# A change to a kernel

A Trainium2 kernel in raw Bass. Each change is traced through the code before it is run; then its result is given, and at the end why.

## The inputs

From the reference program:

~~~python
D_MODEL = 1024
BATCH = 1
SEQ = 512
DEPTH = 2
HEAD_DIM = 64
Q_BLOCK = 128
EPS = 1e-6
NEG_INF = -1e30
A_HEADS = 8
A_PATTERNS = ((128, 1), (512, 4), (2048, 16))
B_HEADS = 4
B_DK = 64
B_DV = 128
B_GATE_RANK = 16
B_GATE_TAU = 16.0
B_CHUNK = 64
C_HEADS = 8
C_KV_HEADS = 2
C_WINDOW = 128
D_HEADS = 8
D_Q_RANK = 384
D_KV_RANK = 256
D_NOPE = 64
D_ROPE = 32
D_V = 64
ROPE_BASE = 10000.0
D_FF = -(-8 * D_MODEL // (3 * 256)) * 256
L0_IN_SIZES = (A_HEADS * HEAD_DIM, A_HEADS * HEAD_DIM, A_HEADS * HEAD_DIM,
               B_HEADS * B_DK, B_HEADS * B_DK, B_HEADS * B_DV, B_HEADS * B_DV, B_GATE_RANK)
L0_IN = sum(L0_IN_SIZES)
L0_MIX = A_HEADS * HEAD_DIM + B_HEADS * B_DV
L1_IN_SIZES = (C_HEADS * HEAD_DIM, C_KV_HEADS * HEAD_DIM, C_KV_HEADS * HEAD_DIM,
               D_Q_RANK, D_KV_RANK, D_ROPE)
L1_IN = sum(L1_IN_SIZES)
L1_MIX = C_HEADS * HEAD_DIM + D_HEADS * D_V
N_EVEN = (DEPTH + 1) // 2
N_ODD = DEPTH // 2
GRID_W = 64
CTX_LEN = 256
N_MIXERS = 2
def setup_inputs(seed=0):
    out = dict(first_inputs(seed))
    for name, value in second_inputs(seed + 1).items():
        if name != "x":
            out[name + "_2"] = value
    return out
def setup_inputs(seed=0):
    import zlib
    import numpy as np
    out = dict(_drawn_inputs(seed))
    spreads = {}
    factors = {'norm_ffn_post': 3.097,
     'gla_norm': 3.304,
     'mla_q_norm': 8.0,
     'mla_kv_norm': 7.469,
     'ctx_2': 2.899,
     'c_ctx_2': 3.631,
     'norm1_g_2': 2.757,
     'norm2_g_2': 3.103,
     'ga_b_in_2': 8.0,
     'ga_ln_g_2': 8.0,
     'ga_ln_b_2': 8.0,
     'ga_b_s_2': 5.233,
     'ga_b_out_2': 8.0,
     'rw_w1_2': 8.0,
     'rw_w2_2': 8.0,
     'rw_a0_2': 3.274,
     'rw_a1_2': 6.447,
     'rw_a2_2': 6.36,
     'rw_k_k_2': 172.128,
     'rw_k_a_2': 2.945,
     'rw_ln_g_2': 6.78,
     'rw_ln_b_2': 62.059,
     'moe_b_grp_2': 8.0,
     'moe_b_exp_2': 8.0,
     'swa_sinks': 24.155}
    for name, (base, spread) in spreads.items():
        noise = np.random.default_rng([zlib.crc32(name.encode()), seed]).standard_normal(out[name].shape)
        drawn = base * np.exp(spread * noise) if base else spread * noise
        out[name] = jnp.asarray(drawn.astype(out[name].dtype))
    for name, factor in factors.items():
        out[name] = (out[name] * factor).astype(out[name].dtype)
    return out
~~~

## The kernel

This version passes the check below. Parts that the changes do not touch are left out, as marked.

~~~python
import math
from contextlib import ExitStack
import numpy as np
import concourse.bass as bass
from concourse import mybir
F32 = mybir.dt.float32
F32R = mybir.dt.float32r
I32 = mybir.dt.int32
ACT = mybir.ActivationFunctionType
ALU = mybir.AluOpType
AX = mybir.AxisListType
P = 128
D = 1024
# ... lines 14 to 16 left out
KD = D // P
NT = SEQ // P
# ... lines 19 to 23 left out
    def __init__(self, nc, name):
        self.nc, self.name = nc, name
    def __enter__(self):
        self.stack = ExitStack()
        self.sems = []
        return self
    def sb(self, name, shape, dt=F32):
        return self.stack.enter_context(self.nc.sbuf_tensor(f"{self.name}_{name}", shape, dt))
    def ps(self, name, shape, dt=F32):
        return self.stack.enter_context(self.nc.psum_tensor(f"{self.name}_{name}", shape, dt))
    def sem(self, name):
        s = self.nc.alloc_semaphore(f"{self.name}_{name}")
        self.sems.append(s)
        return s
# ... lines 38 to 50 left out
    def __init__(self, eng, sem, base=0):
        self.eng, self.sem, self.base, self.n = eng, sem, base, 0
# ... lines 53 to 61 left out
    for _ in range(n):
# ... lines 63 to 164 left out
                        mm = nc.tensor.matmul(view(g), const["ones"][0:1, 0:aw], bias, start=False, stop=True)
# ... lines 166 to 183 left out
    def __init__(self, nc, name, mem, w, ring, side=None):
        width = w.shape[1]
        sides = {"side": side} if side else {}
        self.sources = [w[k * P:(k + 1) * P, :] for k in range(ring)]
        self.tiles = [mem.enter_context(nc.sbuf_tensor(f"{name}_w{b}", [P, width], F32, **sides)) for b in range(ring)]
        self.sems = [nc.alloc_semaphore(f"{name}_loaded{b}") for b in range(ring)]
    def load(self, sp):
        for dst, src, done in zip(self.tiles, self.sources, self.sems):
            sp.dma_start(dst[:], src).then_inc(done, 16)
def project_split(nc, name, S, idle, hT, n_tok, jobs, parts=None, aside=None, fetch=None, shift=None, ring=4, ahead=None, stored=None):
# ... lines 194 to 197 left out
        w_hi, w_lo = ([st.sb(f"w_{n}{u}", [P, BANK], F32R) for u in range(2)] for n in ("hi", "lo"))
        x_hi, x_lo = ([st.sb(f"x_{n}{u}", [P, hT.shape[2]], F32R) for u in range(2)] for n in ("hi", "lo"))
        banks = [st.ps(f"bank{b}", [P, BANK]) for b in range(8)]
        loaded = ahead.sems if ahead else [st.sem(f"loaded{b}") for b in range(RAW)]
# ... lines 202 to 361 left out
def norm_transpose(nc, name, S, tiles, hT, cols=None, rows=None, h_dram=None, scaled=True, lo=None):
    T = len(tiles)
    width = tiles[0].shape[1]
    kd = width // P
# ... lines 366 to 401 left out
        G = T * halves
# ... lines 403 to 486 left out
    far, extra = np.where(seen, delta, BIG).astype(f), np.where(seen, np.log(np.maximum(count, 1)) * 8.0, 0.0).astype(f)
# ... lines 488 to 495 left out
    def __init__(self, nc, name, pairs, first):
        self.pairs, self.first = pairs, first
        self.sem = nc.alloc_semaphore(name + "_loaded")
# ... lines 499 to 530 left out
        cum, mid, last = st.sb("cum", [P, SEQ]), st.sb("mid", [P, SEQ]), st.sb("last", [P, SEQ])
# ... lines 532 to 818 left out
    def __init__(self, nc, name, mem, w_gate_up):
        self.nc, self.source = nc, w_gate_up[0:1].rearrange("a p g k f -> (a p) g k f")
        self.w = mem.enter_context(nc.sbuf_tensor(name + "_w", [P, 2, KD, P], F32, side="right"))
        self.hi, self.lo = (mem.enter_context(nc.sbuf_tensor(f"{name}_w_{n}0", [P, 2, KD, P], F32R, side="right")) for n in ("hi", "lo"))
        self.loaded, self.hi_made = nc.alloc_semaphore(name + "_w_loaded"), nc.alloc_semaphore(name + "_w_hi_made")
# ... lines 824 to 847 left out
        acc_hi, acc_lo = (st.sb(f"ada_{n}", [P, 2, AC], F32R) for n in ("hi", "lo"))
        ones = st.sb("ones", [P, Q], F32R)
# ... lines 850 to 855 left out
        loaded, hi_made, lo_made = st.sem("loaded"), st.sem("hi_made"), st.sem("lo_made")
# ... lines 857 to 1044 left out
    half = D_ROPE // 2
# ... lines 1046 to 1059 left out
    TURN, KPE, QN, KN, X0, X1, V = range(7)
# ... lines 1061 to 1324 left out
        loaded = st.sem("loaded")
# ... lines 1326 to 1331 left out
def project_bridge(nc, name, S, hT, w, post_row, x_tiles, dest=None, gain_row=None, lo=None, first=None, late=None, cols=None, ctx=(), ctx_rows=None, ahead=None, following=None):
    KT = w.shape[0] // P
    RAW, TAIL = len(ahead.tiles) if ahead else 3, 4
    RING = TAIL + 1
    T = len(x_tiles)
    with Stage(nc, name) as st:
        raw = ahead.tiles if ahead else [st.sb(f"w{b}", [P, D]) for b in range(RAW)]
        w_hi, w_lo = ([st.sb(f"w_{n}{u}", [P, D], F32R) for u in range(RING)] for n in ("hi", "lo"))
        x_hi, x_lo = ([st.sb(f"x_{n}{u}", [P, SEQ], F32R) for u in range(RING)] for n in ("hi", "lo"))
# ... lines 1341 to 1346 left out
        loaded = ahead.sems if ahead else [st.sem(f"loaded{b}") for b in range(RAW)]
        rows_loaded = st.sem("rows_loaded")
# ... lines 1349 to 1353 left out
        half = [slice(0, BANK), slice(BANK, D)]
# ... lines 1355 to 1555 left out
    T = len(x_tiles)
# ... lines 1557 to 1620 left out
def first_block(nc, S, a, x_tiles, c_tiles, hT_all, mods, first_rows, after):
# ... lines 1622 to 1629 left out
        def sb(n, shape):
            return mem.enter_context(nc.sbuf_tensor(n, shape, F32))
# ... lines 1632 to 1664 left out
        def sb(n, shape):
            return mem.enter_context(nc.sbuf_tensor(n, shape, F32))
# ... lines 1667 to 1684 left out
    with ExitStack() as mem:
        with mo_memory, ExitStack() as pair:
            hi, lo = (pair.enter_context(nc.sbuf_tensor(f"f1_h_{n}", [P, KD, SEQ], F32R, side="right")) for n in ("hi", "lo"))
            first = FirstUnit(nc, "f1u", pair, a["ffn_w_gate_up"][1])
# ... lines 1689 to 1694 left out
        S.gmi_memory, S.gmi_rows = after, RowsAhead(nc, "gmi_rows", after, a["ga_w_in_2"][:, 0:BANK], 3, "right")
# ... lines 1696 to 1712 left out
    q_cols, half = np.arange(8 * HQ).reshape(8, HQ), D_ROPE // 2
# ... lines 1714 to 1723 left out
E_GROUPS, E_PER, N_EXP, HID = 4, 8, 32, 512
# ... lines 1725 to 1729 left out
def gate_project(nc, name, S, uT, v, stats, ln_cols, ws, offset, ws_loaded, w_out, tiles, streams, gate_rows, R, H):
    gain, shift = ln_cols
    T, G = len(tiles), 3
    KT = w_out.shape[0] // P
    RAW, TAIL = 3, 2
    RING = TAIL + 1
# ... lines 1736 to 1738 left out
    with Stage(nc, name) as st:
        raw = [st.sb(f"w{b}", [P, BANK]) for b in range(RAW)]
        w_hi, w_lo = ([st.sb(f"w_{n}{u}", [P, D], F32R) for u in range(RING)] for n in ("hi", "lo"))
        x_hi, x_lo = ([st.sb(f"x_{n}{u}", [P, W], F32R) for u in range(RING)] for n in ("hi", "lo"))
# ... lines 1743 to 1747 left out
        loaded = [st.sem(f"loaded{b}") for b in range(RAW)]
# ... lines 1749 to 1756 left out
        half = [slice(0, BANK), slice(BANK, D)]
        gates = [v[:, 0, 0:D], v[:, 0, D:2 * D]]
        xn = [v[:, 1, 0:D], v[:, 1, D:2 * D], v[:, 2, 0:D], v[:, 3, 0:D], v[:, 3, D:2 * D], v[:, 4, 0:D]]
        xT = [x.rearrange("p (k n) -> p k n", n=P) for x in (v[:, 2, D:2 * D], v[:, 4, D:2 * D], v[:, 5, 0:D])]
# ... lines 1761 to 2033 left out
SPILL_PAIRS = (12, 8)
BASE_PAIRS = N_EXP // 2
RING = 6
def route(nc, name, S, H, T, spill_pairs, prefill):
# ... lines 2038 to 2040 left out
    with Stage(nc, name) as st:
        def sb(n, shape, dt=F32):
            return st.sb(n, shape, dt)
        logits, weight = H.logits, H.weight
        columns = 1 + H.streams
        rank4, rank8, before, tokens, evens, steps_of, base, spill = (H.consts[n] for n in ("rank4", "rank8", "before", "tokens", "evens", "steps", "base", "spill"))
# ... lines 2047 to 2052 left out
        first = sb("first", [P, T])
        diff, ediff, den, share = sb("diff", [P, T]), sb("ediff", [P, T]), sb("den", [P, T]), sb("share", [P, T])
        E = [sb(f"E{n}", [P, T, 4, 8]) for n in range(2)]
        both, ahead = sb("both", [P, T, N_EXP]), sb("ahead", [P, T + 1, N_EXP])
        over = sb("over", [P, N_EXP, M])
        counts, blocks, ends, starts = sb("counts", [P, N_EXP]), sb("blocks", [P, N_EXP]), sb("ends", [P, N_EXP]), sb("starts", [P, N_EXP])
        place, late, picked = sb("place", [P, T, N_EXP]), sb("late", [P, T, N_EXP]), sb("picked", [P, T, N_EXP])
# ... lines 2060 to 2076 left out
        with st.block() as block:
# ... lines 2078 to 2083 left out
            def _(pool):
# ... lines 2085 to 2087 left out
                for n in range(2):
                    for w in range(H.streams):
                        of = slice(0, min(NT, T)) if w == 0 else slice(NT, T)
# ... lines 2091 to 2199 left out
def slot_source(s, e, w_gu, w_d):
    if s < KD // 2:
        return w_gu[bass.ds(e, 1), :, 2 * s:2 * s + 2].rearrange("a p k g f -> (a p) k (g f)")
    d = s - KD // 2
    return w_d[bass.ds(e, 1), :, 2 * d:2 * d + 2].rearrange("a p k f -> (a p) k f")
class RoutedRows:
    def __init__(self, nc, name, a, layer, mods, streams, memory):
        at = 0
        def take(n):
            nonlocal at
            at += n
            return memory[:, at - n:at]
        self.gain = take(D)
        self.scale, self.shift = [take(D) for _ in range(streams)], [take(D) for _ in range(streams)]
        self.w_route = take(KD * 36).rearrange("p (k c) -> p k c", c=36)
        self.bias = take(36)
        self.nc = nc
        self.fetched, self.made = nc.alloc_semaphore(name + "_rows_fetched"), nc.alloc_semaphore(name + "_rows_made")
        self.fetch = [(self.gain, a["norm2_g_2"][layer].partition_broadcast(P))]
        for w in range(streams):
            self.fetch.append((self.scale[w], mods[w, 4 * D:5 * D].partition_broadcast(P)))
            self.fetch.append((self.shift[w], mods[w, 3 * D:4 * D].partition_broadcast(P)))
        self.fetch.append((self.w_route, a["moe_w_route_2"][layer][:, 0:36].rearrange("(k p) c -> p k c", p=P)))
        self.fetch.append((self.bias, a["moe_b_2"][layer][0:36].partition_broadcast(P)))
    def fetch_rows(self, sp):
        for dst, src in self.fetch:
# ... lines 2226 to 2229 left out
    def loaded(self, sp):
# ... lines 2231 to 2244 left out
def moe_front(nc, name, S, tiles, streams, R, sum_sq, xn, h, h_stored, logits, consts, first):
    T = len(tiles)
    with Stage(nc, name) as st:
        rms, rstd = st.sb("rms", [P, T]), st.sb("rstd", [P, T])
        xT = [st.sb(f"xT{n}", [P, KD, P]) for n in range(2)]
# ... lines 2250 to 2255 left out
        with st.block() as block:
            @block.sync
            def _(sp):
                for dst, src in consts:
                    sp.dma_start(dst, src).then_inc(consts_loaded, 16)
                for dst, src, done in first:
                    sp.dma_start(dst, src).then_inc(done, 16)
# ... lines 2263 to 2272 left out
            def _(act):
                nc.scalar.activation(rms[:], sum_sq[:], ACT.Sqrt, scale=1.0 / D, bias=S.eps6[:, 0:1]).then_inc(rms_ready, 1)
                for t in range(T):
# ... lines 2276 to 2278 left out
                    nc.scalar.activation(xT[t % 2][:, 0:4, :], tp[(2 * t) % 4][:], ACT.Copy).then_inc(copied_low, 1)
                    act.wait_ge(turned, 2 * t + 2)
                    nc.scalar.activation(xT[t % 2][:, 4:8, :], tp[(2 * t + 1) % 4][:], ACT.Copy).then_inc(copied_high, 1)
# ... lines 2282 to 2297 left out
            def _(pe):
                def logit(t):
# ... lines 2300 to 2303 left out
                    for d in range(KD):
                        mm = nc.tensor.matmul(p_l[t % 2][:], xT[t % 2][:, d, :], R.w_route[:, d, :], start=(d == 0), stop=(d == KD - 1))
# ... lines 2306 to 2318 left out
class LastShares:
    def __init__(self, nc, name, mem, T):
        def sb(n, shape, dt):
            return mem.enter_context(nc.sbuf_tensor(f"{name}_{n}", shape, dt))
# ... lines 2323 to 2329 stand in the diff
    halves = (slice(0, UNIT), slice(UNIT, P))
    cols = (slice(0, BANK), slice(BANK, D))
    n_spill = 2 * spill_pairs
    B = 2 * T
    PLAN = SHARES[T]
    first_share = [sum(PLAN[:n]) for n in range(len(PLAN) + 1)]
    ASIDE = first_share[GU + 1]
    assert first_share[-1] == B and PLAN[GU + 1] <= 2
    with Stage(nc, name) as st:
        erow, rows = H.spilled, H.rows
        xg, xT = st.sb("xg", [P, D]), st.sb("xT", [P, KD, P])
# ... lines 2341 to 2347 stand in the diff
        p_y = [st.ps(f"p_y{n}", [P, BANK]) for n in range(2)]
        p_s = st.ps("p_s", [P, BANK])
        gathered = S.gathered
        slot_used = st.sem("slot_used")
        rows_loaded, rows_ready, gather_free = st.sem("rows_loaded"), st.sem("rows_ready"), st.sem("gather_free")
# ... lines 2353 to 2358 stand in the diff
            return eng.value_load(erow[0:1, n_spill:n_spill + 1], min_val=0, max_val=spill_pairs)
        def share_bank(k):
            if k < ASIDE:
                return (p_s, p_y[0], p_y[1])[k % 3]
            return (p_g, p_u)[k - ASIDE]
        def share_of(k):
            return k % T, cols[k // T], k // T
        with st.block() as block:
            @block.sync
            def _(sp):
                def refill(i, pair):
                    for s in range(RING):
# ... lines 2371 to 2377 stand in the diff
                    sp.dma_start(row, src.partition_broadcast(P)).then_inc(rows_loaded, 16)
                sp.dma_start(iota, token_row.partition_broadcast(P)).then_inc(rows_loaded, 16)
# ... lines 2380 to 2386 stand in the diff
                        pair = [sp.value_load(erow[0:1, bass.ds(2 * j + half, 1)], min_val=0, max_val=N_EXP - 1) for half in range(2)]
                        refill(j + BASE_PAIRS, pair)
                sp.wait_ge(rows_loaded, 16 * n_rows)
            @block.gpsimd
            def _(pool):
                def gather():
                    pool.indirect_dma_start(xg[:], None, H.h, bass.IndirectOffsetOnAxis(rows[:, 0:1], 0)).then_inc(gathered, 16)
                def next_gather(i):
                    pool.wait_ge(rows_ready, i + 1)
# ... lines 2396 to 2401 stand in the diff
                with pool.Fori(0, spill_pairs) as j:
                    with pool.If(j < spilled):
                        next_gather(j + BASE_PAIRS)
                pool.wait_ge(gathered, 16 * spilled + 16 * BASE_PAIRS + 16)
            @block.tensor
            def _(pe):
# ... lines 2408 to 2414 left out
                def scatter(i, point):
                    for k in range(first_share[point], first_share[point + 1]):
                        t, c, h = share_of(k)
                        if k == 0:
                            pe.wait_ge(place_made, i + 1)
                            pe.wait_ge(y_scaled, 2 * i + 2)
                        if t == 0:
                            pe.wait_ge(y_lo_made, 2 * i + h + 1)
                        if 3 <= k < ASIDE:
                            pe.wait_ge(shares_added, B * i + B + k - 2)
# ... lines 2425 to 2457 stand in the diff
                            kh = 2 * (s - GU) + k
                            for n in range(2):
                                for half, r in enumerate(halves):
# ... lines 2461 to 2469 stand in the diff
                        pair(j + BASE_PAIRS)
            @block.scalar
            def _(act):
                spilled = spilled_pairs(act)
                def copy_x():
                    nc.scalar.activation(xT[:, 0:4, :], p_x[0][:], ACT.Copy).then_inc(x_copied[0], 1)
                def pair(i):
                    act.wait_ge(slot_used, RING * i + GU)
                    act.wait_ge(gated, i + 1)
                    nc.scalar.activation(sg[:], p_g[:], ACT.Silu).then_inc(silu_ready, 1)
                    act.wait_ge(a_turned, i + 1)
                    nc.scalar.activation(aT[:], p_a[:], ACT.Copy).then_inc(a_copied, 1)
                    act.wait_ge(x_turned, 2 * i + 3)
                    copy_x()
                    for h, c in enumerate(cols):
                        act.wait_ge(y_scaled, 2 * i + h + 3)
                        nc.scalar.activation(last.hi[:, c], yg[:, c], ACT.Copy).then_inc(y_hi_made, 1)
                act.wait_ge(x_turned, 1)
                copy_x()
                with act.Fori(0, BASE_PAIRS) as i:
                    pair(i)
                with act.Fori(0, spill_pairs) as j:
                    with act.If(j < spilled):
                        pair(j + BASE_PAIRS)
            @block.vector
            def _(dve):
                V = nc.vector
                spilled = spilled_pairs(dve)
                def copy_x():
                    V.tensor_copy(xT[:, 4:8, :], p_x[1][:]).then_inc(x_copied[1], 1)
                def add_shares(i, point):
                    for k in range(first_share[point], first_share[point + 1]):
                        t, c, _ = share_of(k)
                        dve.wait_ge(scattered, B * i + k + 1)
# ... lines 2504 to 2522 stand in the diff
                    ins = V.tensor_scalar(grow, gates[0], here[:, 1, :], None, ALU.mult)
                    if G > 1:
                        ins.then_inc(grow_step, 1)
                        dve.wait_ge(grow_step, i + 1)
                        ins = V.scalar_tensor_tensor(out=grow, in0=gates[1], scalar=here[:, 2, :], in1=grow, op0=ALU.mult, op1=ALU.add)
                    ins.then_inc(grow_made, 1)
                    dve.wait_ge(grow_made, i + 1)
                    dve.wait_ge(slot_used, RING * i + RING)
                    for h, c in enumerate(cols):
                        V.tensor_tensor(yg[:, c], p_y[h][:], grow[:, c], ALU.mult).then_inc(y_scaled, 1)
                    for h, c in enumerate(cols):
                        dve.wait_ge(y_scaled, 2 * i + h + 3)
# ... lines 2535 to 2552 stand in the diff
                        pair(j + BASE_PAIRS)
def finish_norm(nc, name, S, tiles, last, hT=None, gain=None, out=None, following=None):
    T = len(tiles)
    TURNS = 3
    cols = (slice(0, BANK), slice(BANK, D))
    with Stage(nc, name) as st:
# ... lines 2559 to 2563 left out
        scattered, shares_added = st.sem("scattered"), st.sem("shares_added")
# ... lines 2565 to 2568 left out
        with st.block() as block:
# ... lines 2570 to 2579 left out
            def _(act):
                steps = Chain(act, act_step)
                def invert(t):
                    act.wait_ge(shares_added, 2 * t + 2)
# ... lines 2584 to 2600 left out
            def _(dve):
                V = nc.vector
                def add(t):
                    for h, c in enumerate(cols):
                        dve.wait_ge(scattered, 2 * t + h + 1)
                        V.tensor_tensor(tiles[t][0][:, c], tiles[t][0][:, c], share[h][:], ALU.add).then_inc(shares_added, 1)
                def finish(t):
                    dve.wait_ge(rstd_made, t + 1)
                    dve.wait_ge(shares_added, 2 * t + 2)
# ... lines 2610 to 2631 left out
            def _(pe):
                def scatter(t):
                    for h, c in enumerate(cols):
                        if t:
                            pe.wait_ge(shares_added, 2 * t + h - 1)
                        at = slice(t * P, (t + 1) * P)
                        nc.tensor.matmul(share[h][:], last.place[:, at], last.hi[:, c], start=True, stop=False)
                        nc.tensor.matmul(share[h][:], last.place[:, at], last.lo[:, c], start=False, stop=True).then_inc(scattered, 1)
# ... lines 2640 to 2653 left out
def route_tables():
    i = np.arange(P)
    return {"rank8": np.tile(np.arange(8, 0, -1, dtype=np.float32), (P, 1)),
# ... lines 2657 to 2661 left out
            "token_row": np.arange(NA * P, dtype=np.float32),
            "token_ids": (np.arange(NA)[None, :] * P + i[:, None]).astype(np.float32)}
SECOND_COLS = (("norm1_g_2", 2 * KD), ("ga_b_in_2_u", W_GMLP // P), ("ga_ln_g_2", GROUPS), ("ga_ln_b_2", GROUPS))
class Routing:
    def __init__(self, nc, name, mem, a, T, streams, spill_pairs):
        def sb(n, shape, dt=F32):
            return mem.enter_context(nc.sbuf_tensor(f"{name}_{n}", shape, dt))
        n_pairs = BASE_PAIRS + spill_pairs
        self.h = dram(nc, name + "_h", [T * P, D])
        self.h_stored = nc.alloc_semaphore(name + "_h_stored")
        self.weight = sb("weight", [P, 2, T])
        self.streams = streams
        self.slots = sb("slots", [P, 1 + streams, n_pairs])
        self.consts, self.loads = {}, []
        for n, (w, src, dt) in route_consts(a, T, spill_pairs).items():
            self.consts[n] = sb(n, [P, w], dt)
# ... lines 2678 to 2683 stand in the diff
    spill_pairs = SPILL_PAIRS[layer]
    assert 2 * spill_pairs >= 2 * T * P // UNIT - 1
    w_gu, w_d = a["moe_w_gu_2"][layer], a["moe_w_down_2"][layer]
    slot_loaded = S.ring_sems[layer]
# ... lines 2688 to 2696 stand in the diff
                    moe_front(nc, name + "f", S, [t for t, _ in tiles], [w for _, w in tiles], R, sum_sq, xn, H.h, H.h_stored, H.logits, H.loads, early)
# ... lines 2698 to 2704 stand in the diff
        self.tables, self.late, self.late_loaded, self.step, self.added = tables, late, late_loaded, step, added
    def load(self, sp, t):
        self.tables.load(sp, t)
        if t == self.step:
            sp.wait_ge(self.added, NA)
            sp.dma_start(*self.late).then_inc(self.late_loaded, 16)
    def loaded(self, sp):
        self.tables.loaded(sp)
        sp.wait_ge(self.late_loaded, 16)
def gmlp(nc, S, a, x_tiles, c_tiles, hT, mods, R, H):
    tiles = x_tiles + c_tiles
    with ExitStack() as mem:
        def sb(n, shape):
            return mem.enter_context(nc.sbuf_tensor("gm_" + n, shape, F32))
        uT, v = sb("uT", [P, GROUPS, ALL]), sb("v", [P, NA, W_GMLP])
        stats = sb("stats", [P, NA, W_GMLP // BANK, 6])
        gate_rows = [mods[w, 2 * D:3 * D].partition_broadcast(P) for w in range(2)]
        ws, offset = sb("w_s", [P, GROUPS, P]), sb("offset", [P, GROUPS, P])
        bias_u = S.second_cols[:, 2 * KD:2 * KD + W_GMLP // P]
        with ExitStack() as mem2:
            brow = mem2.enter_context(nc.sbuf_tensor("gm_brow", [P, W_GMLP], F32))
            gates = [mem2.enter_context(nc.sbuf_tensor(f"gm_gate{w}", [P, D], F32)) for w in range(2)]
            gated_bias = [ws[:, 8 * w:8 * w + 8, :].rearrange("p g n -> p (g n)") for w in range(2)]
            ws_loaded = nc.alloc_semaphore("gm_w_s_loaded")
            bias_gated, bias_added = nc.alloc_semaphore("gm_bias_gated"), nc.alloc_semaphore("gm_bias_added")
# ... lines 2730 to 2769 left out
        gate_project(nc, "gmo", S, uT, v, stats, (S.second_cols[:, 32:48], S.second_cols[:, 48:64]), ws, offset, ws_loaded, a["ga_w_out_2"], tiles,
                     [int(j >= NT) for j in range(NA)], gate_rows, R, H)
def rp_rows(S, nc, a):
    S.rp_memory = ExitStack()
    S.rp_rows = RowsAhead(nc, "rp2_rows", S.rp_memory, a["rw_wk_2"][:, 0:BANK], 4, "right")
    return S.rp_rows
def second_block_a(nc, S, a, x_tiles, c_tiles, hT, mods):
    with ExitStack() as mem:
        R = RoutedRows(nc, "moe0", a, 0, mods[0], 2, hT[:].rearrange("p k t -> p (k t)"))
        H = Routing(nc, "moe0", mem, a, NA, 2, SPILL_PAIRS[0])
        gmlp(nc, S, a, x_tiles, c_tiles, hT, mods[0], R, H)
        scale_shift, ends = S.mod_cols[1], [mods[0, w, 5 * D:6 * D] for w in range(2)]
# ... lines 2782 to 2788 stand in the diff
    out = {n: np.ascontiguousarray(g(n)[0]) for n in ("ga_w_in_2", "ga_w_out_2", "ga_b_out_2")}
    for n in ("ada_w_2", "ada_b_2", "norm2_g_2"):
        out[n] = np.ascontiguousarray(g(n))
    out["ctx_2"] = np.ascontiguousarray(g("ctx_2")[0])
# ... lines 2793 to 2799 left out
    out["moe_w_gu_2"] = np.ascontiguousarray(gu.reshape(2, N_EXP, 2, KD, P, HID).transpose(0, 1, 4, 3, 2, 5))
    out["moe_w_down_2"] = np.ascontiguousarray(g("moe_w_down_2").reshape(2, N_EXP, HID // P, P, D).transpose(0, 1, 3, 2, 4))
# ... lines 2802 to 2811 left out
class TokenShift:
    def __init__(self, nc, hT, xx):
        self.nc, self.hT, self.xx = nc, hT, xx
    def shift(self, steps, k):
        hT, xx, C, V = self.hT, self.xx, CTX, self.nc.vector
# ... lines 2817 to 2845 left out
def rwkv_scan(nc, name, S, a, kF, rF, sgF, aF, vS, y, bonus_rows, wo, last):
# ... lines 2847 to 2859 left out
    with Stage(nc, name) as st:
        sb = st.sb
# ... lines 2862 to 2869 left out
        lw, L, G, H1, H2, sq, ka, km, t1, e_neg = (sb(n, [P, ALL]) for n in ("lw", "L", "G", "H1", "H2", "sq", "ka", "km", "t1", "e_neg"))
# ... lines 2871 to 2882 left out
        T = sb("T", [P, STEPS, CH])
        R = [sb("R0", [P, STEPS, CH]), last.R]
# ... lines 2885 to 2889 left out
        bon = sb("bonus", [P, NT])
# ... lines 2891 to 2903 left out
        s = {n: st.sem(n) for n in names} | last.sems
        v_loaded = [st.sem(f"v_loaded{u}") for u in range(2)]
        LOADS = 6
        lo, hi = slice(0, HK), slice(HK, P)
# ... lines 2908 to 2925 left out
        with st.block() as block:
# ... lines 2927 to 3093 left out
            def _(dve):
# ... lines 3095 to 3099 left out
                def factor_part(c, h, at):
# ... lines 3101 to 3113 left out
                    if at in (8, 9):
# ... lines 3115 to 3117 left out
                        last = V.scalar_tensor_tensor(out=H1[:, o], in0=lw[:, o], scalar=sides[:, 1:2], in1=G[:, o], op0=ALU.mult, op1=ALU.add)
# ... lines 3119 to 3235 left out
            def _(pe):
# ... lines 3237 to 3241 left out
                def side(n):
# ... lines 3243 to 3294 left out
                def body(h, walk, ahead):
# ... lines 3296 to 3304 left out
                    def bonus(crossed):
# ... lines 3306 to 3391 left out
def rwkv_tables():
# ... lines 3393 to 3396 left out
    early, same = i[:, None] < i[None, :], i[:, None] == i[None, :]
# ... lines 3398 to 3412 left out
class LastWalk:
    def __init__(self, nc, name, mem):
        def sb(n, shape, dt=F32):
            return mem.enter_context(nc.sbuf_tensor(f"{name}_{n}", shape, dt, side="right"))
        self.w = sb("w0", [P, STEPS])
        self.eed = sb("eed0", [P, STEPS - 1, CH])
        self.at_rt = sb("at_rt0", [P, 2, STEPS, CH])
        self.pairs = sb("pairs1", [P, STEPS, 4, CH])
        self.bkT = sb("bkT1", [P, STEPS, 2, CH])
        self.R = sb("R1", [P, STEPS, CH])
        self.v = sb("v1", [P, STEPS, HK])
        self.sems = {n: nc.alloc_semaphore(f"{name}_{n}") for n in WALK_SEMS}
        self.Sm, self.X, self.SA = sb("Sm", [P, HK]), sb("X", [P, HK]), sb("SA", [P, HK])
def walk_finish(nc, name, S, a, walk, y, bonus, gate, wo, x_tiles, mods, R, H):
    halves = [slice(0, BANK), slice(BANK, D)]
    lat = SEQ // CH
    lo, hi = slice(0, HK), slice(HK, P)
    EARLY = D - P
    early, last = slice(0, EARLY), slice(EARLY, D)
# ... lines 3432 to 3434 left out
    with Stage(nc, name) as st:
        gain, row = st.sb("gain", [P, D]), st.sb("row", [P, D])
        g = [st.sb(f"gate{u}", [P, EARLY]) for u in range(2)]
        w_hi, w_lo = ([st.sb(f"w_{n}{k}", [P, D], F32R) for k in range(KD)] for n in ("hi", "lo"))
        squares_of = [st.sb(f"sq{u}", [P, D]) for u in range(2)]
        sq, xT = [x[:, early] for x in squares_of], [x[:].rearrange("p (d n) -> p d n", n=P) for x in squares_of]
# ... lines 3441 to 3444 left out
        x_hi, x_lo = ([st.sb(f"x_{n}{u}", [P, KD - 1, P], F32R) for u in range(2)] for n in ("hi", "lo"))
        x7_hi, x7_lo = (st.sb(f"x7_{n}", [P, NT, P], F32R) for n in ("hi", "lo"))
# ... lines 3447 to 3477 left out
        with st.block() as block:
# ... lines 3479 to 3505 left out
            def _(pe):
# ... lines 3507 to 3594 left out
                done = 0
# ... lines 3596 to 3624 left out
            def _(act):
# ... lines 3626 to 3674 left out
                ASIDE = {1: (square, 0), 2: (square, 1), 3: (invert, 0), 8: (square, 2), 9: (invert, 1)}
# ... lines 3676 to 3805 left out
class GateWeights:
    RANK = 160
    def __init__(self, nc, a, memory, at):
        self.tiles = {n: memory.enter_context(nc.sbuf_tensor(f"rg_first_{n}", [P, KD, w], F32)) for n, w in (("w", P), ("a", P), ("g", self.RANK))}
        self.tiles_loaded = nc.alloc_semaphore("rg_first_loaded")
        self.sources = {"w": a["rw_w1_2"], "a": a["rw_a1_2"], "g": a["rw_g1_2"]}
        self.at = at
# ... lines 3813 to 3816 left out
    def loaded(self, sp):
        return
def rwkv_gates(nc, name, S, a, hT, xx, c, sgF, aF, gate, ahead, pending):
    RK = ahead.RANK
    pending, last_stores = pending
    MIX, RING = 4, 4
    LOW = ("w", "a", "g")
    MU = {"w": 1, "a": 4, "g": 5}
    with Stage(nc, name) as st:
        first, first_loaded = ahead.tiles, ahead.tiles_loaded
        st.sems += [first_loaded] + [stored for stored, _ in pending]
        second = {n: st.sb(f"second_{n}", [P, D]) for n in ("w", "a")}
# ... lines 3829 to 3834 left out
        ring = [st.ps(f"ring{n}", [P, 2 * BANK]) for n in range(RING)]
# ... lines 3836 to 3840 left out
        lo, hi = slice(0, HK), slice(HK, P)
# ... lines 3842 to 3848 left out
        with st.block() as block:
# ... lines 3850 to 3873 left out
            def _(dve):
# ... lines 3875 to 3886 left out
                for s, (kind, j, q) in enumerate(slots):
                    if kind == "g":
                        dve.wait_ge(summed, s + 1)
                        nc.vector.tensor_copy(gt[:, j, q * BANK:(q + 1) * BANK], ring[s % RING][:, 0:BANK]).then_inc(copied, 1)
            @block.scalar
            def _(act):
                A = nc.scalar.activation
                act.wait_ge(low_summed, 1)
                A(low["w"][:], ring[0][:, LEAD:], ACT.Tanh).then_inc(low_ready["w"], 1)
                act.wait_ge(low_summed, 3)
                A(low_g[:, 0, :], ring[2][:, 0:BANK], ACT.Sigmoid)
                A(low_g[0:RK - P, 1, :], ring[2][0:RK - P, BANK:], ACT.Sigmoid).then_inc(low_ready["g"], 1)
# ... lines 3899 to 3913 left out
            def _(pe):
                pe.wait_ge(first_loaded, 16 * len(LOW))
                for i, n in enumerate(LOW):
# ... lines 3917 to 3928 left out
                    pe.sem_inc(low_summed, 1)
# ... lines 3930 to 3957 left out
def rwkv(nc, S, a, x_tiles, c_tiles, hT, mods, mem, take_rows):
# ... lines 3959 to 3970 left out
    with ExitStack() as m1:
        xx = m1.enter_context(nc.sbuf_tensor("rw_xx", [P, KD, ALL], F32))
# ... lines 3973 to 3985 left out
        with ExitStack() as m2:
# ... lines 3987 to 3991 left out
            stored = [nc.alloc_semaphore(f"rp_stored{u}") for u in range(2)]
# ... lines 3993 to 4020 left out
    y, bonus = (mem.enter_context(nc.sbuf_tensor(f"rw_{n}", [P, NT, D], F32)) for n in ("y", "bonus"))
    with ExitStack() as walk_memory:
        walk = LastWalk(nc, "walk", walk_memory)
        rwkv_scan(nc, "scan", S, a, kF, rF, sgF, aF, vS, y, bonus, wo, walk)
        R, H = take_rows()
        walk_finish(nc, "rwf", S, a, walk, y, bonus, gate, wo, x_tiles, mods, R, H)
    return R, H, y, bonus
def second_block_b(nc, S, a, x_tiles, c_tiles, hT, mods, out):
    with ExitStack() as mem:
        def take_rows():
            memory = mem.enter_context(nc.sbuf_tensor("moe1_rows", [P, ROWS_FLOATS + 2 * D], F32))
# ... lines 4032 to 4038 stand in the diff
    out = {n: np.ascontiguousarray(g(n)[0]) for n in ("rw_wr_2", "rw_wk_2", "rw_wv_2", "rw_wo_2", "rw_g1_2", "rw_g2_2", "rw_ln_g_2", "rw_ln_b_2")}
    out["final_g_2"] = np.ascontiguousarray(g("final_g_2"))
    for n in ("rw_w1_2", "rw_a1_2"):
        out[n] = np.ascontiguousarray(np.concatenate([g(n)[0, 0], g(n)[0, 1]], 1))
# ... lines 4043 to 4048 left out
def network(nc, a, out):
    Stage.zeroed = []
    S = Shared()
    with ExitStack() as mem:
        def sb(n, shape):
            return mem.enter_context(nc.sbuf_tensor(n, shape, F32))
        S.ring_sems = [[nc.alloc_semaphore(f"slot_loaded{l}{n}") for n in range(RING)] for l in range(2)]
        S.pool_sems = [[nc.alloc_semaphore(f"pool_dma{l}{n}") for n in range(1)] for l in range(2)]
        S.ident, S.ones, S.eps = sb("identity", [P, P]), sb("ones", [P, P]), sb("epsilons", [P, 4])
        S.eps6 = S.eps[:, 0:1]
        S.first_cols, S.second_cols, S.rw_cols = sb("first_columns", [P, 37]), sb("second_columns", [P, 64]), sb("rwkv_columns", [P, 88])
        mod_cols = sb("mod_columns", [P, 2, 4, KD])
        S.mod_cols = [[(mod_cols[:, l, 0], mod_cols[:, l, 1]), (mod_cols[:, l, 2], mod_cols[:, l, 3])] for l in range(2)]
        S.cond = sb("condition", [P, KD, 2])
        S.rw_norm1 = S.rw_cols[:, 10 * KD:11 * KD]
        x = sb("x", [P, NT, D])
        hT_mem = ExitStack()
        taken = []
        xc = hT_mem.enter_context(nc.sbuf_tensor("xc", [P, NA - NT, D], F32))
        c_tiles = [xc[:, t, :] for t in range(NA - NT)]
        def take_hT():
            taken.append(1)
            return hT_mem.enter_context(nc.sbuf_tensor(f"hT{len(taken)}", [P, KD, ALL], F32))
        def take(n, shape):
            return hT_mem.enter_context(nc.sbuf_tensor(n, shape, F32))
        hT = take_hT()
        S.take, S.take_hT, S.free_hT = take, take_hT, hT_mem.close
        mods = dram(nc, "mods", [2, 2, N_MOD * D])
        tok = "(t p) d -> p t d"
        x_tiles = [x[:, t, :] for t in range(NT)]
# ... lines 4079 to 4084 left out
        S.xc = xc
# ... lines 4086 to 4104 left out
~~~

## The check

Each version is built for the chip and then run in the instruction-level simulator with its race detector on. The run must end, and the outputs must be finite and agree with the reference within bounds. A version can fail by a data race, a semaphore race, a deadlock, NaN or inf, wrong values, a read of memory that it has not written, or a refusal by the build. The simulator fills memory that was never written with NaN and refuses most reads of bytes that still belong to an earlier tile. The race detector takes semaphore waits and drains, with what follows from them, as order. Queue order serves between TensorE's matmuls and transposes, except in the row-tile case below; on another engine it does not order a compute instruction's write after an earlier compute instruction's read, whatever the distance. It also counts as data races, when nothing orders them, two engines on one PSUM bank and 32-partition quadrant, reads included; two matmuls from different row tiles of one tiling mode into one bank and quadrant; and two Pool instructions in which different Q7 cores both read or both write the same 16 partitions, the cores being counted from each operand's start partition. A wait on an engine's compute instruction covers its earlier compute instructions. Most reads of SBUF or PSUM bytes last written under another tensor's name are refused, padding included.

## Change 1, to the kernel above

~~~diff
--- before.py
+++ after.py
@@ -2323,7 +2323,7 @@
         self.place = sb("place", [P, T * P], F32R)
         self.hi, self.lo = sb("y_hi", [P, D], F32R), sb("y_lo", [P, D], F32R)
 SHARES = {4: (0, 2, 2, 1, 2, 1), 6: (1, 3, 3, 2, 2, 1)}
-def experts_run(nc, name, S, spill_pairs, H, w_gu, w_d, tiles, gate_rows, token_row, spare, last, ring, slot_loaded, late, last_row):
+def experts_run(nc, name, S, spill_pairs, H, w_gu, w_d, tiles, gate_rows, token_row, spare, last, ring, slot_loaded, late, last_row, ahead):
     KH = HID // P
     GU = KD // 2
     T, G = len(tiles), len(gate_rows)
@@ -2341,7 +2341,7 @@
         sg, act_in = st.sb("gate", [P, HID]), st.sb("gated", [P, HID])
         aT = st.sb("gatedT", [P, KH, P])
         gates, grow, yg = spare[0:G], spare[G], spare[G + 1]
-        iota = spare[G + 2][:, 0:T * P]
+        iota = st.sb("iota", [P, T * P])[:]
         here = st.sb("here", [P, 1 + G, 1])
         p_x = [st.ps(f"p_x{n}", [P, 4, P]) for n in range(2)]
         p_g, p_u, p_a = st.ps("p_g", [P, HID]), st.ps("p_u", [P, HID]), st.ps("p_a", [P, KH, P])
@@ -2353,6 +2353,8 @@
         x_turned, x_copied = st.sem("x_turned"), [st.sem("x_copied0"), st.sem("x_copied1")]
         silu_ready, gated, a_turned, a_copied = (st.sem(n) for n in ("silu_ready", "gated", "a_turned", "a_copied"))
         here_read, place_made, grow_made, grow_step = (st.sem(n) for n in ("here_read", "place_made", "grow_made", "grow_step"))
+        gather_issued = st.sem("gather_issued")
+        st.sems += ahead.loaded
         y_scaled, y_hi_made, y_lo_made, scattered, shares_added = (st.sem(n) for n in ("y_scaled", "y_hi_made", "y_lo_made", "scattered", "shares_added"))
         n_rows = G + 1 + (last_row is not None)
         def spilled_pairs(eng):
@@ -2371,7 +2373,18 @@
                         sp.wait_ge(slot_used, RING * (i - 1) + s + 1)
                         for half in range(2):
                             sp.dma_start(ring[:, s, half], slot_source(s, pair[half], w_gu, w_d)).then_inc(slot_loaded[s], 16)
-                sp.wait_ge(gathered, 16)
+                def refill_second():
+                    for s in range(RING):
+                        for half in range(2):
+                            if ahead.of(s, half) is None:
+                                sp.wait_ge(slot_used, s + 1)
+                                sp.dma_start(ring[:, s, half], slot_source(s, 2 + half, w_gu, w_d)).then_inc(slot_loaded[s], 16)
+                def refill_third():
+                    for s in range(RING):
+                        for half in range(2):
+                            sp.wait_ge(slot_used, s + 1 if ahead.of(s, 0) and ahead.of(s, 1) else RING + s + 1)
+                            sp.dma_start(ring[:, s, half], slot_source(s, 4 + half, w_gu, w_d)).then_inc(slot_loaded[s], 16)
+                sp.wait_ge(gather_issued, 1)
                 for dst, src, done in late:
                     sp.dma_start(dst, src).then_inc(done, 16)
                 for row, src in zip(gates, gate_rows):
@@ -2380,7 +2393,9 @@
                 if last_row is not None:
                     sp.dma_start(last_row[0], last_row[1].partition_broadcast(P)).then_inc(rows_loaded, 16)
                 spilled = spilled_pairs(sp)
-                with sp.Fori(0, BASE_PAIRS - 1) as i:
+                refill_second()
+                refill_third()
+                with sp.Fori(2, BASE_PAIRS - 1) as i:
                     refill(i + 1, (2 * i + 2, 2 * i + 3))
                 with sp.Fori(0, spill_pairs) as j:
                     with sp.If(j < spilled):
@@ -2396,6 +2411,7 @@
                     pool.sem_inc(gather_free, 1)
                     gather()
                 gather()
+                pool.sem_inc(gather_issued, 1)
                 spilled = spilled_pairs(pool)
                 with pool.Fori(0, BASE_PAIRS) as i:
                     next_gather(i)
@@ -2425,33 +2441,49 @@
                         at = slice(t * P, (t + 1) * P)
                         nc.tensor.matmul(share_bank(k)[:], last.place[:, at], last.hi[:, c], start=True, stop=False)
                         nc.tensor.matmul(share_bank(k)[:], last.place[:, at], last.lo[:, c], start=False, stop=True).then_inc(scattered, 1)
-                def pair(i):
+                def weights(s, half, second):
+                    place = ahead.of(s, half) if second else None
+                    return ring[:, s, half] if place is None else place[0]
+                def await_slot(i, s, second):
+                    taken = [ahead.of(s, half) for half in range(2) if ahead.of(s, half)]
+                    if second:
+                        for _, loaded in taken:
+                            pe.wait_ge(loaded, 16)
+                    if second and len(taken) == 2:
+                        return
+                    first = not second and isinstance(i, int) and i == 0
+                    pe.wait_ge(slot_loaded[s], 32 * i + 32 - (0 if first else 16 * len(taken)))
+                def pair(i, first=False, second=False):
                     pe.wait_ge(x_copied[0], i + 1)
                     pe.wait_ge(x_copied[1], i + 1)
                     pe.wait_ge(gated, i + 1)
-                    pe.wait_ge(shares_added, B * i + B)
+                    if not first:
+                        pe.wait_ge(shares_added, B * i + B)
                     for s in range(GU):
-                        pe.wait_ge(slot_loaded[s], 32 * i + 32)
+                        await_slot(i, s, second)
                         for k in range(2):
                             kd = 2 * s + k
                             for g, p in enumerate((p_g, p_u)):
                                 for half, r in enumerate(halves):
-                                    mm = nc.tensor.matmul(p[r, :], xT[:, kd, r], ring[:, s, half, k, g * HID:(g + 1) * HID],
+                                    mm = nc.tensor.matmul(p[r, :], xT[:, kd, r], weights(s, half, second)[:, k, g * HID:(g + 1) * HID],
                                                           start=(kd == 0), stop=(kd == KD - 1), skip_group_check=True)
                         mm.then_inc(slot_used, 1)
-                        if s < GU - 1:
+                        if s < GU - 1 and not first:
                             scatter(i, s)
                     pe.wait_ge(gathered, 16 * i + 32)
                     turn_x()
-                    scatter(i, GU - 1)
-                    scatter(i, GU)
+                    if not first:
+                        scatter(i, GU - 1)
+                        scatter(i, GU)
                     pe.wait_ge(gated, i + 2)
                     for k in range(KH):
                         mm = nc.tensor.transpose(p_a[:, k, :], act_in[:, k * P:(k + 1) * P], S.ident[:, :])
                     mm.then_inc(a_turned, 1)
-                    scatter(i, GU + 1)
+                    if not first:
+                        scatter(i, GU + 1)
                     pe.wait_ge(a_copied, i + 1)
-                    pe.wait_ge(shares_added, B * i + B + ASIDE)
+                    if not first:
+                        pe.wait_ge(shares_added, B * i + B + ASIDE)
                     for s in range(GU, RING):
                         pe.wait_ge(slot_loaded[s], 32 * i + 32)
                         for k in range(2):
@@ -2461,9 +2493,12 @@
                                     mm = nc.tensor.matmul(p_y[n][r, :], aT[:, kh, r], ring[:, s, half, k, n * BANK:(n + 1) * BANK],
                                                           start=(kh == 0), stop=(kh == KH - 1), skip_group_check=True)
                         mm.then_inc(slot_used, 1)
+                pe.sem_inc(scattered, B)
                 pe.wait_ge(gathered, 16)
                 turn_x()
-                with pe.Fori(0, BASE_PAIRS) as i:
+                pair(0, first=True)
+                pair(1, second=True)
+                with pe.Fori(2, BASE_PAIRS) as i:
                     pair(i)
                 with pe.Fori(0, spill_pairs) as j:
                     with pe.If(j < spilled):
@@ -2504,19 +2539,23 @@
                         V.tensor_tensor(tiles[t][:, c], tiles[t][:, c], share_bank(k)[:], ALU.add).then_inc(shares_added, 1)
                 def next_rows(i):
                     V.tensor_copy(rows[:], H.table[:, bass.ds(i + 1, 1)]).then_inc(rows_ready, 1)
-                def pair(i):
+                def pair(i, first=False):
                     next_rows(i)
-                    dve.wait_ge(shares_added, B * i + B)
-                    for s in range(GU - 1):
-                        add_shares(i, s)
+                    if not first:
+                        dve.wait_ge(shares_added, B * i + B)
+                        for s in range(GU - 1):
+                            add_shares(i, s)
                     dve.wait_ge(silu_ready, i + 1)
                     dve.wait_ge(slot_used, RING * i + GU)
                     V.tensor_tensor(act_in[:], sg[:], p_u[:], ALU.mult).then_inc(gated, 1)
-                    add_shares(i, GU - 1)
-                    add_shares(i, GU)
-                    add_shares(i, GU + 1)
+                    if not first:
+                        add_shares(i, GU - 1)
+                        add_shares(i, GU)
+                        add_shares(i, GU + 1)
                     dve.wait_ge(x_turned, 2 * i + 4)
                     copy_x()
+                    if first:
+                        dve.wait_ge(rows_loaded, 16 * n_rows)
                     V.tensor_copy(here[:], H.slots[:, :, bass.ds(i, 1)]).then_inc(here_read, 1)
                     dve.wait_ge(here_read, i + 1)
                     V.tensor_scalar(last.place[:], iota, here[:, 0, :], None, ALU.is_equal).then_inc(place_made, 1)
@@ -2535,18 +2574,14 @@
                         dve.wait_ge(y_hi_made, 2 * i + h + 1)
                         V.tensor_tensor(last.lo[:, c], yg[:, c], last.hi[:, c], ALU.subtract).then_inc(y_lo_made, 1)
                 dve.sem_inc(gated, 1)
-                dve.sem_inc(shares_added, B)
-                ones = S.ones[:].rearrange("p (o n) -> p o n", o=1)
-                for dst, n in ((last.place, T), (last.hi, KD), (last.lo, KD)):
-                    ins = V.tensor_scalar(dst[:].rearrange("p (o n) -> p o n", n=P), ones.broadcast_to([P, n, P]), 0.0, None, ALU.mult)
-                    if n == T:
-                        ins.then_inc(place_made, 1)
-                ins.then_inc(y_lo_made, 2)
+                dve.sem_inc(shares_added, 2 * B)
+                dve.sem_inc(place_made, 1)
+                dve.sem_inc(y_lo_made, 2)
                 dve.sem_inc(y_scaled, 2)
                 dve.wait_ge(x_turned, 2)
                 copy_x()
-                dve.wait_ge(rows_loaded, 16 * n_rows)
-                with dve.Fori(0, BASE_PAIRS) as i:
+                pair(0, first=True)
+                with dve.Fori(1, BASE_PAIRS) as i:
                     pair(i)
                 with dve.Fori(0, spill_pairs) as j:
                     with dve.If(j < spilled):
@@ -2678,6 +2713,15 @@
             self.loads.append((self.consts[n][:], src))
         self.table, self.rows, self.spilled = sb("table", [P, n_pairs + 1], I32), sb("first_rows", [P, 1], I32), sb("spilled", [1, 2 * spill_pairs + 1], I32)
         self.logits = sb("logits", [P, T, 36])
+EARLY_SLOTS = (5, 4)
+class ExtraSlots:
+    def __init__(self, places, loaded):
+        self.places, self.loaded = places, loaded
+    def of(self, s, half):
+        for n, (slot, side, tile) in enumerate(self.places):
+            if (slot, side) == (s, half):
+                return tile, self.loaded[n]
+        return None
 def moe(nc, name, S, a, layer, streams, R, H, sum_sq, gate_rows, spare, finish, last_row=None):
     tiles = [(t, w) for ts, w in streams for t in ts]
     T = len(tiles)
@@ -2688,9 +2732,11 @@
     GU = KD // 2
     with ExitStack() as shares:
         last = LastShares(nc, name + "_last", shares, T)
-        with nc.sbuf_tensor(f"{name}_ring", [P, RING, 2, 2, D], F32) as ring:
+        with nc.sbuf_tensor(f"{name}_ring", [P, RING, 2, 2, D], F32) as ring, nc.sbuf_tensor(f"{name}_extra", [P, 2, 2, D], F32) as extra:
             first = [(ring[:, s, half], slot_source(s, half, w_gu, w_d), slot_loaded[s]) for s in range(RING) for half in range(2)]
-            early, late = first[0:2 * GU], first[2 * GU:]
+            ahead = ExtraSlots([(0, 0, extra[:, 0]), (0, 1, extra[:, 1]), (1, 0, spare[-1].rearrange("p (k f) -> p k f", k=2))], [nc.alloc_semaphore(f"{name}_extra_loaded{n}") for n in range(3)])
+            second = [(dst, slot_source(s, 2 + half, w_gu, w_d), done) for (s, half, dst), done in zip(ahead.places, ahead.loaded)]
+            early, late = first[0:2 * EARLY_SLOTS[layer]], first[2 * EARLY_SLOTS[layer]:] + second
             with ExitStack() as mem:
                 if sum_sq is not None:
                     xn = [mem.enter_context(nc.sbuf_tensor(f"{name}_xn{t}", [P, D], F32)) for t in range(T)]
@@ -2698,7 +2744,7 @@
                     early = []
                 route(nc, name + "r", S, H, T, spill_pairs, early)
             S.gathered = S.pool_sems[layer][0]
-            experts_run(nc, name + "e", S, spill_pairs, H, w_gu, w_d, [t for t, _ in tiles], gate_rows, a["token_row"][0:T * P], spare, last, ring, slot_loaded, late, last_row)
+            experts_run(nc, name + "e", S, spill_pairs, H, w_gu, w_d, [t for t, _ in tiles], gate_rows, a["token_row"][0:T * P], spare, last, ring, slot_loaded, late, last_row, ahead)
         finish(last)
 class MixerTables:
     def __init__(self, tables, late, late_loaded, step, added):
@@ -2782,7 +2828,7 @@
         turned = [(x, scale_shift[0], CTX + t * P) for t, x in enumerate(x_tiles)] + [(x, scale_shift[1], t * P) for t, x in enumerate(c_tiles)]
         flat = hT[:].rearrange("p k t -> p (k t)")
         moe(nc, "moe0", S, a, 0, ((x_tiles, 0), (c_tiles, 1)), R, H, None,
-            ends, [flat[:, n * D:(n + 1) * D] for n in range(5)],
+            ends, [flat[:, n * D:(n + 1) * D] for n in range(4)] + [flat[:, 4 * D:6 * D]],
             lambda last: finish_norm(nc, "moe0c", S, turned, last, hT=hT, following=rp_rows(S, nc, a)))
 def second_layout(inp):
     g = lambda n: np.asarray(inp[n])
@@ -4032,7 +4078,7 @@
             return RoutedRows(nc, "moe1", a, 1, mods[1], 1, memory), Routing(nc, "moe1", mem, a, NT, 1, SPILL_PAIRS[1])
         R, H, y, bonus = rwkv(nc, S, a, x_tiles, c_tiles, hT, mods[1], mem, take_rows)
         final_row = bonus[:, 1, :]
-        moe(nc, "moe1", S, a, 1, ((x_tiles, 0),), R, H, None, [mods[1, 0, 5 * D:6 * D]], [y[:, t, :] for t in range(NT)] + [bonus[:, 0, :]],
+        moe(nc, "moe1", S, a, 1, ((x_tiles, 0),), R, H, None, [mods[1, 0, 5 * D:6 * D]], [y[:, t, :] for t in range(3)] + [bonus[:, 2:4, :].rearrange("p t c -> p (t c)")],
             lambda last: finish_norm(nc, "moe1c", S, [(x, None, 0) for x in x_tiles], last, gain=final_row, out=out), (final_row, a["final_g_2"]))
 def rwkv_layout(inp):
     g = lambda n: np.asarray(inp[n])
~~~

### Trace

1. Hunks in order.
 - Signature gains `ahead`. `iota` becomes its own tensor [P, T*P]. Semaphore `gather_issued` is added and `ahead.loaded` joins `st.sems`.
 - SP: `gathered` wait becomes `gather_issued`; `refill_second` and `refill_third` are added; the loop starts at 2.
 - Pool: `sem_inc(gather_issued, 1)`.
 - PE: `weights`, `await_slot`, pairs 0 and 1 peeled, `sem_inc(scattered, B)`.
 - DVE: pair 0 peeled, zeroing of `last.*` removed, presets changed, `rows_loaded` wait moved.
 - `moe`: `extra` [P,2,2,D], three places (slot 0 both halves, slot 1 half 0), `EARLY_SLOTS = (5, 4)`, `late` extended.
 - Callers: spare[-1] becomes two rows wide, `flat[4D:6D]` and `bonus[:, 2:4]`.

2. Slot counts. RING=6, GU=4. Does `slot_loaded[s]` match its waits?
 - Slot 0: pair 0 adds 32; pair 1 uses `extra`; `refill_third` brings it to 64. Pair 2 waits 96-32=64.
 - Slot 1: 32, then half 1 from `refill_second` gives 48, then 80. Pair 0 waits 32 because `first` is true there; pair 1 waits 64-16=48; pair 2 waits 96-16=80.
 - Slots 2 to 5: 32, 64, 96 against 32, 64, 96.
 - Pair 15, slot 0: loads total 32*15=480; the wait is 512-32=480. Spilled pairs continue the same formula.
 Each wait equals the sum of everything issued so far, and later loads are held behind `slot_used`, so no other increment can meet it.

3. Ring overwrite. `refill_second` waits `slot_used >= s+1`, which is pair 0's use of slot s. `refill_third` waits 1 for slot 0, whose ring bytes pair 1 never reads, and 6+s+1 for the others, which is pair 1's use. `Fori(2, 15)` calls `refill(i+1)` for pairs 3 to 15; pair 3 waits 12+s+1. Experts are 2,3 / 4,5 / 6,7 and onward, so none is skipped. Every pair still makes six `slot_used` increments, since in PE's `pair` only the scatters and the `shares_added` waits are guarded by `first`.

4. Can SP stall? Pair 1 needs `late` (issued first), then `refill_second`, whose largest wait is 6, met by pair 0 alone. Pair 0 needs early slots plus `late` (slot 5 in layer 0, slots 4 and 5 in layer 1). The rows go out before `refill_second`, so the DVE's wait in pair 0 is met. No cycle.

5. Weaker wait. What did `gathered >= 16` order? The transfers behind it write ring slots, extra places, gate rows, `iota` and, in layer 1, the final row; the gather reads `rows` and `H.h` and writes `xg`. No bytes are shared. A store of `H.h` that still read the spare rows would matter, but Pool's printed block has no wait before the first `gather()`. Whatever makes `H.h` complete therefore precedes that point, and `gather_issued` follows the gather on Pool. The Trainium skill's DMA page says the ordering available to a kernel author is the completion semaphore; here nothing that SP issues needs this gather's completion; `turn_x` does, and it still waits `gathered >= 16`.

6. `rows` is rewritten by `next_rows(0)`: is the first gather's read over? DVE has `dve.wait_ge(x_turned, 2)` before `pair(0, first=True)`, and `turn_x` comes after `pe.wait_ge(gathered, 16)`. Ordered.

7. Presets, with B=12 in layer 0 and 8 in layer 1.
 - `shares_added` starts at 2B. PE and DVE at pair 1 wait 2B; scatter k waits 2B+k-2; the aside wait is 2B+ASIDE; pair 1 ends at 3B, which pair 2 waits for.
 - `scattered` starts at B; DVE pair 1 waits B+k+1.
 - `place_made`: preset 1, pair 0 makes 2; pair 1 waits 2.
 - `y_lo_made`: preset 2, then 3 and 4; pair 1 waits 3 and 4.
 - `y_scaled`: preset 2, then 4; pair 1 waits 4.
 No remaining wait can be satisfied by a preset in place of work that it needs.

8. What does the now immediately met wait of 2B leave open in pair 1? PE overwrites `p_g` and `p_u`, read in pair 0 by ACT and DVE. `pe.wait_ge(gated, 2)` follows DVE's product, which waits `silu_ready`. The first scatter overwrites `p_y`, read by DVE; `y_scaled >= 4` at k == 0 covers both halves. With T=4 the plan begins with 0 shares, so k=0 falls at point 1, still before any share writes. The skill's PSUM page warns that two engines on one bank and quadrant collide, reads included; these two waits separate them.

9. Removed zeroing: is `last` read before writing? Pair 0 does no scatter. DVE writes all of `place`, ACT both halves of `hi`, DVE both halves of `lo` in pair 0; pair 1 waits on `place_made` and `y_lo_made`, and `lo` follows `y_hi_made`. In pair 1, `place` is rewritten after `add_shares(1, GU+1)` has waited `scattered` to 2B, so PE's reads are over. ACT's rewriting of `hi` waits `y_scaled >= 5`, behind that.

10. Moved rows wait. `iota` and `gates` are first read after `dve.wait_ge(rows_loaded, 16 * n_rows)` in pair 0. The earlier instructions there (`next_rows`, product, `copy_x`) touch none of those rows. `iota` is filled by DMA under its own name.

11. Extra places. Layer 0: hT holds 8*768=6144=6D floats, so `flat[4D:6D]` is in bounds; gates use rows 0 and 1, `grow` 2, `yg` 3. It overlies the last rows of `RoutedRows`, whose printed use is `moe_front`, finished before this stage. Layer 1: gates, `grow`, `yg` are y0, y1, y2; `bonus[2:4]` is contiguous and apart from `final_row` at bonus[1]. Views are [P, 2, D], and columns `g*HID` fit D=1024. PE waits each loaded semaphore for 16 before pair 1 reads. They are plain F32 SBUF operands like the ring.

12. `finish_norm` writes hT and reads the final row after the stage; PE's pair 1 reads finished long before. `ahead.loaded` gets one DMA each and is waited by PE inside the stage, so its clearing at the stage's end has its wait behind it.

13. Space in layer 1, bytes: x 16384; y and bonus 32768; ring 98304; extra 16384; last 10240; stage 16416 with `iota`. Sum 190496. Rows are `ROWS_FLOATS + 2*D`; `ROWS_FLOATS` is left out. The takes for one stream need 3D+324 floats, 13584 bytes, giving 204080. Named globals add about 2144, routing roughly 2200: near 208400 against about 212,800. It fits if the hidden names are as small as their uses; hidden residents cannot be counted. Layer 0 has hT and xc in place of y and bonus and no separate rows tensor, so it is smaller.

14. Weighing: counts, bank reuse and first writes all agree. The riskiest new access is PE's pair 1 reading `spare[-1]`; `pe.wait_ge(loaded, 16)` closes it. What remains is space in layer 1, where the sum is close and partly unseen. The forecast is a pass.

Verdict before the run: it passes the check (chance of passing: 83 in 100).

### Result

The version passed the check. It also gave the right result on a Trainium2 chip.

## Why change 1 passed

A near version failed with a semaphore race:

~~~text
SemaphoreRace: PE (I-15283) waits for semaphore $101 slot_loaded01 >= 48, which can be met by SP (I-14859) (incremented it to 48) and also by SP (I-14881) (incremented it to 64): on hardware the wait may pass after either.
~~~

From that version to this one:

~~~diff
--- before.py
+++ after.py
@@ -2383,5 +2383,5 @@
                     for s in range(RING):
                         for half in range(2):
-                            sp.wait_ge(slot_used, s + 1 if ahead.of(s, half) else RING + s + 1)
+                            sp.wait_ge(slot_used, s + 1 if ahead.of(s, 0) and ahead.of(s, 1) else RING + s + 1)
                             sp.dma_start(ring[:, s, half], slot_source(s, 4 + half, w_gu, w_d)).then_inc(slot_loaded[s], 16)
                 sp.wait_ge(gather_issued, 1)
~~~

The place most easily broken is slot 1 in the second pair. There only half 0 comes from `extra`-style memory (`spare[-1]`); half 1 comes from the ring, so PE waits `slot_loaded[1]` for 64-16=48: 32 from the first pair plus 16 from `refill_second`.

`refill_third` adds to the same semaphore. Its wait, `s + 1 if ahead.of(s, 0) and ahead.of(s, 1) else RING + s + 1`, gives 8 for both halves of slot 1. PE reaches `slot_used` 8 only after its second-pair wait on 48 has passed.

The near version tested `ahead.of(s, half)` alone. For (1, 0) it therefore waited only 2, which the first pair meets. The ring bytes of half 0 were free, so the bytes were safe, but the count was not: the load of half 0 could raise `slot_loaded01` while PE still waited for 48. The message names increments to 48 (I-14859) and 64 (I-14881); likely these are the second-pair load of half 1 and the third-pair load of half 0.

The rule comes from the message and from the Trainium skill's DMA page: two transfers in flight on one semaphore let the later one's completions fill the count. On a chip PE could then multiply by half 1's old weights; that was not run. Slot 0 waits 1 in both versions, because PE skips its `slot_loaded` wait there.

The trace in hindsight. Steps 2 and 3 decided it: 48 for slot 1, and "6+s+1 for the others", which is 8, the very wait that the near version lacked for half 0.

Step 11 is false where it says of `RoutedRows` "whose printed use is `moe_front`": both callers pass `None` for `sum_sq`, so `moe_front` is not reached, and `gate_project` and `walk_finish` take `R`; both end before `moe` starts.

Step 8 is false where it says "The first scatter overwrites `p_y`": `share_bank(0)` is `p_s`, and k = 1 and k = 2 write `p_y[0]` and `p_y[1]`. Both come after the `y_scaled` wait at k == 0, so its conclusion stands.

Step 5 rested on Pool's printed block and a left-out `route`, step 12 on the left-out end of `Stage`, and step 13 on hidden names. The build shows that the space suffices.

To carry over. When a DMA refill is moved earlier because its bytes are free, check also that its increment cannot meet a pending wait on the semaphore that it shares with the other half of the slot.
